# A change to a kernel

A Trainium2 kernel in raw Bass. Each change is traced through the code before it is run; then its result is given, and at the end why.

## The inputs

From the reference program:

~~~python
D_MODEL = 1024
BATCH = 1
SEQ = 128
DEPTH = 2
DEC_BATCH = 1
DEC_SEQ = 256
PAST_LEN = 128
GRID_W = 64
HEAD_DIM = 64
NA_HEADS = 4
NA_WIDTH = NA_HEADS * HEAD_DIM
NA_WIN_ROWS = 8
NA_WIN_COLS = 16
NA_QBLK_COLS = 16
NA_KBLK_COLS = NA_QBLK_COLS + NA_WIN_COLS
SC_WIDTH = 256
DA_HEADS = 4
DA_DIM = 64
DA_QK_WIDTH = 2 * DA_HEADS * DA_DIM
DA_V_WIDTH = DA_HEADS * 2 * DA_DIM
MIX_WIDTH = NA_WIDTH + SC_WIDTH + DA_V_WIDTH
IN_WIDTH = 3 * NA_WIDTH + 3 * SC_WIDTH + 2 * DA_QK_WIDTH + DA_V_WIDTH
IN_SPLITS = (NA_WIDTH, 2 * NA_WIDTH, 3 * NA_WIDTH,
             3 * NA_WIDTH + SC_WIDTH, 3 * NA_WIDTH + 2 * SC_WIDTH, 3 * NA_WIDTH + 3 * SC_WIDTH,
             3 * NA_WIDTH + 3 * SC_WIDTH + DA_QK_WIDTH, 3 * NA_WIDTH + 3 * SC_WIDTH + 2 * DA_QK_WIDTH)
QBLK = 128
ROPE_BASE = 10000.0
N_EXPERTS = 16
N_EXPERT_GROUPS = 4
EXPERTS_PER_GROUP = N_EXPERTS // N_EXPERT_GROUPS
TOP_K = 2
D_EXPERT = 256
DEEPNORM_ALPHA = (2 * DEPTH) ** 0.25
LN_EPS = 1e-5
def setup_inputs(seed: int = 0) -> dict:
    key = jax.random.key(seed)
    def nrm(i, shape, std):
        return jax.random.normal(jax.random.fold_in(key, i), shape, jnp.float32) * std
    D = D_MODEL
    return {
        "x_prompt": nrm(0, (BATCH, SEQ, D), 1.0),
        "x_sample": nrm(1, (DEC_BATCH, DEC_SEQ, D), 1.0),
        "cache_na_k": nrm(2, (DEC_BATCH, DEPTH, PAST_LEN, NA_HEADS, HEAD_DIM), 1.0),
        "cache_na_v": nrm(3, (DEC_BATCH, DEPTH, PAST_LEN, NA_HEADS, HEAD_DIM), 1.0),
        "cache_da_k": nrm(4, (DEC_BATCH, DEPTH, PAST_LEN, 2 * DA_HEADS, DA_DIM), 1.0),
        "cache_da_v": nrm(5, (DEC_BATCH, DEPTH, PAST_LEN, DA_HEADS, 2 * DA_DIM), 1.0),
        "c": nrm(6, (DEC_BATCH, D), 1.0),
        "c_ctx": nrm(7, (D,), 1.0),
        "w_mod": nrm(8, (DEPTH, D, 6 * D), 0.5 * D ** -0.5),
        "b_mod": nrm(9, (DEPTH, 6 * D), 0.02),
        "w_in": nrm(10, (DEPTH, D, IN_WIDTH), D ** -0.5),
        "na_rel_bias": nrm(11, (DEPTH, NA_HEADS, 2 * NA_WIN_ROWS - 1, 2 * NA_WIN_COLS - 1), 0.1),
        "sc_conv_w": nrm(12, (DEPTH, 3, SC_WIDTH), 3 ** -0.5),
        "sc_conv_b": nrm(13, (DEPTH, SC_WIDTH), 0.02),
        "da_lambda": nrm(14, (DEPTH, 4, DA_DIM), 0.1),
        "da_norm_g": 1.0 + nrm(15, (DEPTH, 2 * DA_DIM), 0.02),
        "w_out": nrm(16, (DEPTH, MIX_WIDTH, D), DEEPNORM_BETA * MIX_WIDTH ** -0.5),
        "ln1_g": 1.0 + nrm(17, (DEPTH, D), 0.02),
        "ln1_b": nrm(18, (DEPTH, D), 0.02),
        "w_router": nrm(19, (D, N_EXPERTS), D ** -0.5),
        "b_router": nrm(20, (N_EXPERTS,), 0.01),
        "moe_w1": nrm(21, (DEPTH, N_EXPERTS, D, D_EXPERT), D ** -0.5),
        "moe_w3": nrm(22, (DEPTH, N_EXPERTS, D, D_EXPERT), D ** -0.5),
        "moe_w2": nrm(23, (DEPTH, N_EXPERTS, D_EXPERT, D), DEEPNORM_BETA * D_EXPERT ** -0.5),
        "ln2_g": 1.0 + nrm(24, (DEPTH, D), 0.02),
        "ln2_b": nrm(25, (DEPTH, D), 0.02),
    }
def setup_inputs(seed=0):
    import zlib
    import numpy as np
    out = dict(_drawn_inputs(seed))
    spreads = {}
    factors = {'cache_na_k': 7.546,
     'cache_na_v': 6.631,
     'na_rel_bias': 64.0,
     'sc_conv_b': 30.94,
     'da_lambda': 4.216,
     'da_norm_g': 28.77,
     'b_router': 2.704}
    for name, (base, spread) in spreads.items():
        noise = np.random.default_rng([zlib.crc32(name.encode()), seed]).standard_normal(out[name].shape)
        drawn = base * np.exp(spread * noise) if base else spread * noise
        out[name] = __import__('jax').numpy.asarray(drawn.astype(out[name].dtype))
    for name, factor in factors.items():
        out[name] = (out[name] * factor).astype(out[name].dtype)
    return out
~~~

## The kernel

This version passes the check below. Parts that the changes do not touch are left out, as marked.

~~~python
from contextlib import ExitStack
import numpy as np
import concourse.bass as bass
from concourse import mybir
ALU = mybir.AluOpType
ACT = mybir.ActivationFunctionType
AX = mybir.AxisListType
F32 = mybir.dt.float32
BF16 = mybir.dt.bfloat16
U32 = mybir.dt.uint32
P = 128
D = 1024
KC = D // P
DEPTH = 2
TILES = 3
T = TILES * P
LAT = 2 * P
GRID_W = 64
DA_HEADS = 4
NA_HEADS = 4
DH = 64
E = 16
# ... lines 23 to 25 left out
PAIRS = E // 2
# ... lines 27 to 30 left out
ALPHA = (2 * DEPTH) ** 0.25
EPS = 1e-5
MASKED = -1.0e30
# ... lines 34 to 43 stand in the diff
PIECES = [("dak", 0), ("dak", 1), ("daq", 0), ("daq", 1), ("nak", 0), ("naq", 0),
# ... lines 45 to 47 left out
V_COL = {"dav": 0, "nav": 512}
# ... lines 49 to 52 left out
SLOT_BANK = {"A": 0, "B": 2, "C": 4, "D": 6, "E": 7}
STEPS = [("da", h, t) for h in range(DA_HEADS) for t in range(TILES)] + \
        [("na", h, t) for h in range(NA_HEADS) for t in range(TILES)]
# ... lines 56 to 62 stand in the diff
        for j in range(TILES if piece in V_COL else 2):
            jobs.append((("proj", proj), "BCA"[proj % 3]))
# ... lines 65 to 73 left out
    for i, (kind, h, t) in enumerate(STEPS):
# ... lines 75 to 78 left out
        jobs.append((("probT", i), "D"))
        if t == 0:
            jobs.append((("out", kind, h), "E"))
# ... lines 82 to 90 stand in the diff
        assert name not in plan, name
        plan[name] = (slot, turn[slot])
# ... lines 93 to 102 stand in the diff
        def sb(name, shape, dt=F32):
            return ctx.enter_context(nc.sbuf_tensor(name, shape, dt))
        def sem(name):
            return ctx.enter_context(nc.semaphore(name))
        big = sb("big", [P, RING * ITEM + 2 * TILES * D + 4608])
        ring = big[:, 0:RING * ITEM].rearrange("p (s n) -> p s n", s=RING)
# ... lines 109 to 116 left out
        cache = sb("cache", [P, 1536])
        bias = attn[:, 0:1536].rearrange("p (h s c) -> p h s c", h=NA_HEADS, s=6)
        probs = attn[:, 1536:3840].rearrange("p (b m k) -> p b m k", b=3, m=2)
        probT = attn[:, 3840:4608].rearrange("p (b k t) -> p b k t", b=2, k=3)
        mod2_b = attn[:, 0:4096].rearrange("p (c v d) -> p c v d", c=2, v=2)
# ... lines 122 to 128 stand in the diff
        convp = sb("convp", [P, 2, 4])
        lamv = sb("lamv", [P, 4, 64])
        lamc = sb("lamc", [P, 2])
        lams = sb("lams", [P, 8])
        gain = sb("gain", [P, P])
# ... lines 134 to 137 left out
        condT = sb("condT", [P, KC, 32])
# ... lines 139 to 163 left out
        psum = ctx.enter_context(nc.psum_tensor("psum", [P, 8, 512], F32))
# ... lines 165 to 171 left out
        h2 = shared[:, 0:3072].rearrange("p (t d) -> p t d", t=TILES)
# ... lines 173 to 183 left out
        arrived = [sem(f"arrived{s}") for s in range(RING)]
        ring_free = sem("ring_free")
        full = {s: sem(f"full_{s}") for s in SLOT_BANK}
        free = {s: sem(f"free_{s}") for s in SLOT_BANK}
        dve_done, act_done, pool_done = sem("dve_done"), sem("act_done"), sem("pool_done")
        const_in_s, x_in_s, layer_in_s = sem("const_in"), sem("x_in"), sem("layer_in")
        bmod_in_s = sem("bmod_in")
        ln_in_s = sem("ln_in")
        cond_exp, cond_ready = sem("cond_exp"), sem("cond_ready")
        constb_ready = sem("constb_ready")
        lam_dot, lam_exp = sem("lam_dot"), sem("lam_exp")
# ... lines 195 to 201 stand in the diff
        bias_ready = sem("bias_ready")
        max_ready, prob_ready, av_done = sem("max_ready"), sem("prob_ready"), sem("av_done")
        ms_ready, rms_ready, on_ready, mix_sc = sem("ms_ready"), sem("rms_ready"), sem("on_ready"), sem("mix_sc")
        h2_ready, h2_stored = sem("h2_ready"), sem("h2_stored")
        mask_ready, sel_ready, sidx_ready = sem("mask_ready"), sem("sel_ready"), sem("sidx_ready")
        table_ready = sem("table_ready")
        pair_done = sem("pair_done")
        expert_in = [sem(f"expert_in{q}") for q in range(BUFS)]
        xg_in, gcol_ready = sem("xg_in"), sem("gcol_ready")
        xT_full, xT_ready, up_full, up_exp, hid_ready, hidT_full, hidT_ready, down_full, yo_ready, yo_stored = (
            sem(n) for n in ("xT_full", "xT_ready", "up_full", "up_exp", "hid_ready", "hidT_full", "hidT_ready",
                             "down_full", "yo_ready", "yo_stored"))
        filled = sem("filled")
        silu_step = sem("silu_step")
        pick_in = [sem(f"pick_in{i}") for i in range(6)]
        x_out = sem("x_out")
        def bank(name, n=1):
            b = SLOT_BANK[plan[name][0]]
            return psum[:, b:b + n, :] if n > 1 else psum[:, b, :]
        def claim(eng, L, name):
            slot, turn = plan[name]
            eng.wait_ge(free[slot], L * turns[slot] + turn + 1)
        def produced(ins, name):
            ins.then_inc(full[plan[name][0]], 1)
        def await_product(eng, L, name):
            slot, turn = plan[name]
            eng.wait_ge(full[slot], L * turns[slot] + turn + 1)
        def read_out(ins, name):
            ins.then_inc(free[plan[name][0]], 1)
# ... lines 231 to 236 stand in the diff
                at[0] = 0
                eng.sem_clear(done)
            def link(ins):
                at[0] += 1
# ... lines 241 to 246 stand in the diff
        def stop_here(eng, name):
            eng.sem_inc(passed[name], 1)
# ... lines 249 to 262 stand in the diff
                for r in range(E):
                    q = r % BUFS
                    if r >= BUFS:
                        sp.wait_ge(pair_done, L * PAIRS + ((r - BUFS) // 2 + 2))
# ... lines 267 to 271 left out
                    with sp.Else():
                        sp.sem_inc(expert_in[q], 16)
# ... lines 274 to 280 stand in the diff
                for k in range(n):
# ... lines 282 to 288 stand in the diff
                        ins = pe.matmul(bank(("mod", v))[32 * g:32 * g + 32, 0:256], condT[:, k, :],
                                        w[g][:, k, :], start=(k == 0), stop=(k == KC - 1),
                                        skip_group_check=True)
# ... lines 292 to 297 stand in the diff
                src = kT[:, c, :] if c < 4 else qT[:, c - 4, :]
                ins = pe.matmul(bank(("rope", c))[:, 0:LAT], swap, src[:, P:P + LAT], start=True, stop=True)
                produced(ins, ("rope", c))
            def score(L, i):
                kind, h, t = STEPS[i]
                claim(pe, L, ("score", i))
                if i == 0:
                    pe.wait_ge(roped, L * 8 + 8)
                    await_read(pe, L, "cacheT")
# ... lines 307 to 318 left out
            def values(kind, h, t, kc):
                w, col = (P, P * h) if kind == "da" else (DH, 512 + DH * h)
# ... lines 321 to 325 left out
            def prob_transposes(L, i):
                kind, h, t = STEPS[i]
# ... lines 328 to 330 left out
            def attend(L, i):
                kind, h, t = STEPS[i]
# ... lines 333 to 353 left out
            def out_proj(L, t):
                name = ("y", t)
                if t == 0:
                    for h in range(DA_HEADS):
                        await_read(pe, L, ("mixT", h))
                        await_read(pe, L, ("out", "na", h))
                    pe.wait_ge(mix_sc, 2 * L + 2)
                claim(pe, L, name)
                y = bank(name, 2).rearrange("p a b -> p (a b)")
                for n in range(4):
                    w = item(L, W_OUT0 + n).rearrange("p (k n) -> p k n", k=KC)
                    for k in range(KC):
                        ins = pe.matmul(y[:, 256 * n:256 * n + 256], mix[:, k, t * P:(t + 1) * P], w[:, k, :],
                                        start=(k == 0), stop=(k == KC - 1), skip_group_check=True)
                    if t == 2:
                        ins.then_inc(ring_free, 1)
                if t == 2:
                    pe.drain().then_inc(full[plan[name][0]], 1)
                else:
                    produced(ins, name)
            def router(L, t):
                pe.wait_ge(h2_ready, 3 * L + t + 1)
                claim(pe, L, ("h2T", t))
                transposes(("h2T", t), KC, lambda k: h2[:, t, :].rearrange("p (a k) -> p a k", k=KC)[:, :, k])
                await_read(pe, L, ("h2T", t))
                claim(pe, L, ("logit", t))
                for k in range(KC):
                    ins = pe.matmul(bank(("logit", t))[:, 0:E], hT[:, k, t * P:(t + 1) * P], routw[:, k, :],
                                    start=(k == 0), stop=(k == KC - 1))
                produced(ins, ("logit", t))
            def expert_block(i, w):
# ... lines 385 to 405 left out
                for n in range(2):
                    for k in range(2):
                        for h in range(2):
                            ins = pe.matmul(psC[HALF * h:HALF * h + HALF, 512 * n:512 * n + 512],
                                            hidT[:, k * P + HALF * h:k * P + HALF * h + HALF],
                                            w[h][:, 2 * DE * KC + D * k + 512 * n:2 * DE * KC + D * k + 512 * n + 512],
                                            start=(k == 0), stop=(k == 1), skip_group_check=True)
                ins.then_inc(down_full, 1)
            for s in SLOT_BANK:
# ... lines 415 to 429 stand in the diff
                    transposes(("hT", t), KC, lambda k: xn[:, t, :].rearrange("p (a k) -> p a k", k=KC)[:, :, k])
# ... lines 431 to 433 left out
                for n, (piece, half_n) in enumerate(PIECES):
                    w = item(L, W_IN0 + n).rearrange("p (k n) -> p k n", k=KC)
                    jobs = TILES if piece in V_COL else 2
# ... lines 437 to 464 left out
                for i, (kind, h, t) in enumerate(STEPS):
# ... lines 466 to 471 left out
                    if mixes < DA_HEADS and i == 3 * mixes + 2 + MIX_DELAY:
                        pe.wait_ge(on_ready, 4 * L + mixes + 1)
# ... lines 474 to 485 stand in the diff
                for t in range(TILES):
# ... lines 487 to 503 left out
                with pe.Fori(0, PAIRS // 2) as two:
                    for odd in range(2):
# ... lines 506 to 513 left out
                        pe.drain().then_inc(pair_done, 1)
        @block.scalar
        def _(act):
            restart, link = chain(act, act_done)
            copy = ACT.Copy
            def normalise(L, n, src, dst):
                act.wait_ge(rstd_ready, 12 * L + n + 1)
                act.activation(dst, src, ACT.Identity, scale=lnv[:, n % 3, 1:2],
                               bias=lnv[:, n % 3, 2:3]).then_inc(xn_ready, 1)
# ... lines 523 to 533 stand in the diff
            act.sem_inc(yo_stored, 16)
            act.sem_inc(state_out, 16)
            with act.Fori(0, DEPTH) as L:
                restart()
                for t in range(TILES):
                    normalise(L, t, x[:, t, :], xn[:, t, :])
                    if t == 0:
                        await_product(act, L, "cacheT")
# ... lines 542 to 551 stand in the diff
                for piece, half_n in PIECES:
                    for j in range(TILES if piece in V_COL else 2):
                        name = ("proj", proj)
                        await_product(act, L, name)
                        if piece in V_COL:
                            col = V_COL[piece] + 256 * half_n
# ... lines 558 to 572 left out
                def exps(i):
                    kind, h, t = STEPS[i]
# ... lines 575 to 584 left out
                def probT_out(i):
                    kind, h, t = STEPS[i]
# ... lines 587 to 595 left out
                for i, (kind, h, t) in enumerate(STEPS):
# ... lines 597 to 607 stand in the diff
                        await_product(act, L, name)
                        if kind == "da":
# ... lines 610 to 621 left out
                def h2T_out(t):
                    name = ("h2T", t)
                    await_product(act, L, name)
                    read_out(act.activation(hT[:, :, t * P:(t + 1) * P],
                                            bank(name, 2).rearrange("p a (b q) -> p (a b) q", q=P), copy), name)
                    act.wait_ge(h2_ready, 3 * L + t + 1)
                    act.dma_start(h2_d[t * P:(t + 1) * P, :], h2[:, t, :]).then_inc(h2_stored, 16)
                def logit_exps(t):
# ... lines 630 to 640 stand in the diff
                count = act.value_load(tabu[0:1, T_COUNT:T_COUNT + 1], min_val=1, max_val=BLOCKS)
                with act.Fori(0, count) as j:
# ... lines 643 to 659 left out
            for t in range(TILES):
                act.wait_ge(gained, 6 * (DEPTH - 1) + 3 + t + 2)
                act.dma_start(y_prompt if t == 0 else y_sample[(t - 1) * P:t * P, :], x[:, t, :]).then_inc(x_out, 16)
            act.wait_ge(x_out, 48)
            act.wait_ge(state_out, 64 * DEPTH + 16)
        @block.vector
        def _(dve):
            restart, link = chain(dve, dve_done)
            tt, ts, stt = dve.tensor_tensor, dve.tensor_scalar, dve.scalar_tensor_tensor
            def norm_stats(L, n, src):
                for half_n in range(2):
                    ins = dve.bn_stats(stats[:, n % 3, half_n, :], src[:, 512 * half_n:512 * half_n + 512])
                    link(ins)
# ... lines 673 to 691 stand in the diff
            dve.tensor_copy(constb[:, 3 * P:3 * P + 6], const[:, C_TOK:C_TOK + 6]).then_inc(constb_ready, 1)
            dve.wait_ge(cond_exp, 1)
            link(ts(conds[:, 1, :, :], conds[:, 0, :, :], 1.0, None, ALU.add))
            link(dve.reciprocal(conds[:, 0, :, :], conds[:, 1, :, :]))
# ... lines 696 to 701 stand in the diff
                for t in range(TILES):
                    dve.wait_ge(gained, 6 * L + 1) if t == 0 else None
                    norm_stats(L, t, x[:, t, :])
                dve.wait_ge(layer_in_s, (L + 1) * 16 * 6)
# ... lines 706 to 715 stand in the diff
                    c = min(t, 1)
                    for k in range(KC):
# ... lines 718 to 720 left out
                for c in range(8):
# ... lines 722 to 727 left out
                    tt(src, src, wide[:, 0:LAT], ALU.add).then_inc(roped, 1)
# ... lines 729 to 733 left out
                def row_max(i):
                    kind, h, t = STEPS[i]
# ... lines 736 to 799 left out
                def residual(t, tmp):
                    ins = stt(x[:, t, :], x[:, t, :], ALPHA, tmp, ALU.mult, ALU.add)
# ... lines 802 to 821 stand in the diff
                    return rt[:, n, :].rearrange("p (g j) -> p g j", j=4)
# ... lines 823 to 834 left out
                for t in range(TILES):
                    await_read(dve, L, ("logit", t))
# ... lines 837 to 855 left out
                link(dve.tensor_copy(v16(10), bank("place")[:, 0:TILES * E]))
                tokens = rt[:, 15, 0:E]
                read_out(dve.tensor_copy(tokens, bank("place")[:, TILES * E:TILES * E + E]), "place")
# ... lines 859 to 943 left out
                with dve.Fori(0, count) as j:
                    i = j + first
                    dve.wait_ge(up_exp, i + 1)
                    ts(silu, silu, 1.0, None, ALU.add).then_inc(silu_step, 1)
# ... lines 948 to 950 left out
                    tt(silu, silu, psD[:, 0:DE], ALU.mult).then_inc(silu_step, 1)
# ... lines 952 to 968 stand in the diff
            def rstd(L, n):
                pool.wait_ge(stats_ready, 12 * L + n + 1)
                b = n % 3
                link(pool.tensor_tensor(lnv[:, b, 0:1], mv[:, b, 1:2], half[:, 3:4], ALU.add))
# ... lines 973 to 1006 stand in the diff
                                   .broadcast_to([P, 6 * NA_HEADS, GRID_W]), ALU.add).then_inc(bias_ready, 1)
                with pool.If(L < 1):
                    pool.wait_ge(ln_in_s, 16)
                    pool.dma_start(moe_d.rearrange("(b p) d -> p b d", p=P),
                                   ln_b[:, 0:1, :].broadcast_to([P, BLOCKS, D])).then_inc(filled, 16)
                    pool.wait_ge(filled, 16)
# ... lines 1013 to 1032 stand in the diff
                stop_here(pool, "pool")
                first = pool.value_load(tabu[0:1, T_FIRST:T_FIRST + 1], min_val=1, max_val=BLOCKS * DEPTH + 1)
                count = pool.value_load(tabu[0:1, T_COUNT:T_COUNT + 1], min_val=1, max_val=BLOCKS)
                with pool.Fori(0, count) as j:
                    i = j + first
                    pool.wait_ge(xT_full, i)
                    pool.tensor_copy(gcol[:, :], gidx[:, bass.ds(j, 1)]).then_inc(gcol_ready, 1)
                    pool.wait_ge(gcol_ready, i + 1)
                    stop_here(pool, "pool")
                    pool.indirect_dma_start(xg, None, h2_d[:, :],
                                            bass.IndirectOffsetOnAxis(gcol[:, 0:1], 0)).then_inc(xg_in, 16)
                pool.wait_ge(yo_stored, (first + count) * 16)
                stop_here(pool, "pool")
                for t in range(TILES):
                    for a in range(2):
# ... lines 1048 to 1057 stand in the diff
    c[:, C_ID:C_ID + P] = np.eye(P)
# ... lines 1059 to 1084 left out
def _experts(w1, w3, w2):
    up = np.concatenate([w1.reshape(DEPTH, E, P, KC, DE), w3.reshape(DEPTH, E, P, KC, DE)], axis=4)
# ... lines 1087 to 1106 stand in the diff
    col = np.clip(np.arange(GRID_W)[None, None, :] - p % GRID_W + 15, 0, 30)
    return np.ascontiguousarray(rel[:, :, row, col].transpose(0, 2, 1, 3, 4))
def kernel(x_prompt, x_sample, cache_na_k, cache_na_v, cache_da_k, cache_da_v, c, c_ctx,
# ... lines 1110 to 1115 left out
    cache = np.concatenate([a(cache_da_k)[0].reshape(DEPTH, P, 512), a(cache_na_k)[0].reshape(DEPTH, P, 256),
# ... lines 1117 to 1119 left out
    ins = {
# ... lines 1121 to 1128 left out
        "lambda_init": np.array([[v, 1.0 - v] for v in lam_init], np.float32),
        "da_gain": a(da_norm_g),
# ... lines 1131 to 1137 stand in the diff
    outs = {"y_prompt": (P, D), "y_sample": (LAT, D), "new_na_k": (DEPTH, P, 256), "new_na_v": (DEPTH, P, 256),
            "new_da_k": (DEPTH, P, 512), "new_da_v": (DEPTH, P, 512)}
# ... lines 1140 to 1147 left out
~~~

## The check

Each version is built for the chip and then run in the instruction-level simulator with its race detector on. The run must end, and the outputs must be finite and agree with the reference within bounds. A version can fail by a data race, a semaphore race, a deadlock, NaN or inf, wrong values, a read of memory that it has not written, or a refusal by the build. The simulator fills memory that was never written with NaN and refuses most reads of bytes that still belong to an earlier tile. The race detector takes semaphore waits and drains, with what follows from them, as order. Queue order serves between TensorE's matmuls and transposes, except in the row-tile case below; on another engine it does not order a compute instruction's write after an earlier compute instruction's read, whatever the distance. It also counts as data races, when nothing orders them, two engines on one PSUM bank and 32-partition quadrant, reads included; two matmuls from different row tiles of one tiling mode into one bank and quadrant; and two Pool instructions in which different Q7 cores both read or both write the same 16 partitions, the cores being counted from each operand's start partition. A wait on an engine's compute instruction covers its earlier compute instructions. Most reads of SBUF or PSUM bytes last written under another tensor's name are refused, padding included.

## Change 1, to the kernel above

~~~diff
--- before.py
+++ after.py
@@ -34,10 +34,7 @@
 RING = 8
 ITEM = 2048
 N_MOD = 6
-MODS = [4 * v for v in range(2)] + [20 + 4 * v for v in range(4)]
-W_IN0 = 8
-W_OUT0 = 36
-ITEMS = 40
+W_IN0, MODS0, W_OUT0, NEXT0, ITEMS = 0, 12, 28, 32, 40
 T_FIRST, T_LAST, T_ACTIVE, T_COUNT, T_START, T_BLOCKS, T_WHO = 0, 1, 2, 3, 4, 12, 20
 KCH = {"dak": 0, "nak": 4}
 QCH = {"daq": 0, "naq": 4, "scc": 6, "scx": 8, "scb": 10}
@@ -56,7 +53,7 @@
 N_STEPS = len(STEPS)
 MIX_DELAY = 4
 def psum_plan():
-    jobs = [("cacheT", "A"), (("mod", 0), "D"), (("mod", 1), "E")]
+    jobs = [("cacheT", "A")]
     jobs += [(("hT", t), "BCA"[t]) for t in range(TILES)]
     proj = 0
     for piece, half in PIECES:
@@ -82,9 +79,10 @@
         if mixes < DA_HEADS and i == 3 * mixes + 2 + MIX_DELAY:
             jobs.append((("mixT", mixes), "D"))
             mixes += 1
-    jobs += [(("y", 0), "A"), (("y", 1), "B"), (("h2T", 0), "C"), (("logit", 0), "D"),
-             (("y", 2), "A"), (("h2T", 1), "B"), (("logit", 1), "E"),
-             (("h2T", 2), "C"), (("logit", 2), "D"), ("place", "E")]
+    jobs += [(("y", t), "ABC"[t]) for t in range(TILES)]
+    for t in range(TILES):
+        jobs += [(("h2T", t), "ABC"[t]), (("logit", t), "DED"[t])]
+    jobs.append(("place", "E"))
     jobs.append(("index", "D"))
     turn, plan = {s: 0 for s in SLOT_BANK}, {}
     for name, slot in jobs:
@@ -93,10 +91,10 @@
         turn[slot] += 1
     return plan, turn
 def hybrid_step_kernel(nc, walls, experts_in, x_in, cond_in, cache_in, bias_in, conv_in, lam_in, lamc_in, gain_in,
-                       ln_in, router_in, brouter_in, bmod_in, const_in,
+                       ln_in, router_in, brouter_in, bmod_in, bmod1_in, const_in,
                        y_prompt, y_sample, new_na_k, new_na_v, new_da_k, new_da_v):
     plan, turns = psum_plan()
-    mod_d = nc.dram_tensor("mod_rows", [2, N_MOD, D], F32, kind="Internal").ap()
+    mod_d = nc.dram_tensor("mod_rows", [2, 4, D], F32, kind="Internal").ap()
     h2_d = nc.dram_tensor("h2_rows", [T, D], F32, kind="Internal").ap()
     moe_d = nc.dram_tensor("moe_rows", [BLOCKS * P, D], F32, kind="Internal").ap()
     with ExitStack() as ctx:
@@ -122,7 +120,8 @@
         gate_b = sb("gate_b", [P, 2, D])
         ln_b = sb("ln_b", [P, 2, D])
         wide = sb("wide", [P, 1280])
-        mrow = sb("mrow", [P, N_MOD, 256])
+        mrow = sb("mrow", [P, 4, 256])
+        bmod1 = sb("bmod1", [P, DEPTH, 2, KC])
         modT = sb("modT", [P, 2, 2, KC])
         const = sb("const", [P, N_KEPT])
         constb = sb("constb", [P, 4 * P + 8], BF16)
@@ -195,7 +194,7 @@
         stats_ready, rstd_ready, xn_ready = sem("stats_ready"), sem("rstd_ready"), sem("xn_ready")
         gained = sem("gained")
         mrow_ready, mod_stored = sem("mrow_ready"), sem("mod_stored")
-        mod_loaded = sem("mod_loaded")
+        mod1_full, mod1_biased, mod1_ready = sem("mod1_full"), sem("mod1_biased"), sem("mod1_ready")
         gate1_in, mod2_in, gate2_in = sem("gate1_in"), sem("mod2_in"), sem("gate2_in")
         roped = sem("roped")
         kout_ready, state_out = sem("kout_ready"), sem("state_out")
@@ -231,6 +230,8 @@
         def await_read(eng, L, name):
             slot, turn = plan[name]
             eng.wait_ge(free[slot], L * turns[slot] + turn + 2)
+        def before_last(L):
+            return L.with_bounds(min_val=0, max_val=DEPTH - 2)
         def chain(eng, done):
             at = [0]
             def restart():
@@ -241,6 +242,7 @@
                 ins.then_inc(done, 1)
                 eng.wait_ge(done, at[0])
             return restart, link
+        ps_mod1 = psum[:, 7, 480:512].rearrange("p (v k c) -> p v k c", v=2, c=2)
         psA, psB, psC, psD = (psum[:, 0:2, :].rearrange("p a b -> p (a b)"), psum[:, 2, :],
                               psum[:, 4:6, :].rearrange("p a b -> p (a b)"), psum[:, 6, :])
         passed = {e: sem(f"passed_{e}") for e in ("sp", "pe", "act", "pool")}
@@ -249,14 +251,23 @@
         block = ctx.enter_context(nc.Block())
         @block.sync
         def _(sp):
+            for s in range(RING):
+                sp.dma_start(ring[:, s, :], walls[s]).then_inc(arrived[s], 16)
             with sp.Fori(0, DEPTH) as L:
                 sp.wait_ge(pair_done, L * PAIRS + 1)
-                for s in range(RING):
-                    sp.dma_start(ring[:, s, :], walls[L * ITEMS + s]).then_inc(arrived[s], 16)
-                with sp.Fori(1, ITEMS // RING) as turn:
+                stop_here(sp, "sp")
+                with sp.If(L > 0):
+                    for s in pick_in:
+                        sp.wait_ge(s, L * 16)
+                    stop_here(sp, "sp")
+                def fill(L, turn):
                     for s in range(RING):
-                        sp.wait_ge(ring_free, L * ITEMS + turn * RING + (s - RING + 1))
-                        sp.dma_start(ring[:, s, :], walls[L * ITEMS + turn * RING + s]).then_inc(arrived[s], 16)
+                        sp.wait_ge(ring_free, L * ITEMS + turn * RING + (s + 1))
+                        sp.dma_start(ring[:, s, :], walls[(L * ITEMS + RING) + turn * RING + s]).then_inc(arrived[s], 16)
+                with sp.Fori(0, NEXT0 // RING) as turn:
+                    fill(L, turn)
+                with sp.If(L < DEPTH - 1):
+                    fill(before_last(L), NEXT0 // RING)
                 sp.wait_ge(table_ready, L + 1)
                 stop_here(sp, "sp")
                 active = sp.value_load(tabu[0:1, T_ACTIVE:T_ACTIVE + 1], min_val=1, max_val=E)
@@ -274,7 +285,7 @@
         @block.tensor
         def _(pe):
             def item(L, j):
-                pe.wait_ge(arrived[j % RING], (L * (ITEMS // RING) + (j // RING + 1)) * 16)
+                pe.wait_ge(arrived[j % RING], (L * (ITEMS // RING) + (j // RING + 2)) * 16)
                 return ring[:, j % RING, :]
             def transposes(name, n, src):
                 out = bank(name, 2).rearrange("p a b -> p (a b)") if n > 4 else bank(name)
@@ -282,7 +293,7 @@
                     ins = pe.transpose(out[:, k * P:(k + 1) * P], src(k), ident)
                 produced(ins, name)
             def mod_vector(L, v):
-                w = [item(L, MODS[v] + g).rearrange("p (k n) -> p k n", k=KC) for g in range(4)]
+                w = [item(L, MODS0 + 4 * (v - 2) + g).rearrange("p (k n) -> p k n", k=KC) for g in range(4)]
                 claim(pe, L, ("mod", v))
                 for k in range(KC):
                     for g in range(4):
@@ -292,6 +303,19 @@
                         if k == KC - 1:
                             ins.then_inc(ring_free, 1)
                 pe.drain().then_inc(full[plan[("mod", v)][0]], 1)
+            def first_mods(items):
+                for v in range(2):
+                    for n in range(4):
+                        w = items(4 * v + n).rearrange("p (c k n) -> p c k n", c=2, k=KC)
+                        for c in range(2):
+                            for k in range(KC):
+                                ins = pe.matmul(ps_mod1[:, v, 2 * n + c, :], w[:, c, k, :], condT[:, k, 0:2],
+                                                start=(k == 0), stop=(k == KC - 1), skip_group_check=True)
+                        ins.then_inc(ring_free, 1)
+                pe.drain().then_inc(mod1_full, 1)
+            def first_item(j):
+                pe.wait_ge(arrived[j], 16)
+                return ring[:, j, :]
             def rope(L, c):
                 await_read(pe, L, ("proj", c))
                 claim(pe, L, ("rope", c))
@@ -415,15 +439,14 @@
                 pe.sem_inc(free[s], 1)
             for s in (pair_done, xT_full, up_full, hidT_full, down_full):
                 pe.sem_inc(s, 1)
-            pe.wait_ge(const_in_s, 80)
+            pe.wait_ge(const_in_s, 96)
             pe.wait_ge(cond_ready, 2)
             pe.wait_ge(constb_ready, 4)
+            first_mods(first_item)
             with pe.Fori(0, DEPTH) as L:
                 pe.wait_ge(layer_in_s, (L + 1) * 16 * 6)
                 claim(pe, L, "cacheT")
                 transposes("cacheT", 6, lambda c: cache[:, c * P:(c + 1) * P])
-                for v in range(2):
-                    mod_vector(L, v)
                 for t in range(TILES):
                     pe.wait_ge(xn_ready, 12 * L + t + 1)
                     claim(pe, L, ("hT", t))
@@ -474,12 +497,13 @@
                         claim(pe, L, ("mixT", mixes))
                         transposes(("mixT", mixes), 3, lambda k: on[:, k, :])
                         mixes += 1
-                out_proj(L, 0)
-                out_proj(L, 1)
-                router(L, 0)
-                out_proj(L, 2)
-                router(L, 1)
-                router(L, 2)
+                for t in range(TILES):
+                    out_proj(L, t)
+                for t in range(TILES):
+                    router(L, t)
+                with pe.If(L < DEPTH - 1):
+                    pe.wait_ge(mod1_ready, L + 1)
+                    first_mods(lambda j: item(L, NEXT0 + j))
                 pe.wait_ge(mask_ready, L + 1)
                 claim(pe, L, "place")
                 place = bank("place")
@@ -523,11 +547,12 @@
             for t in range(TILES):
                 act.dma_start(x[:, t, :], x_in[t]).then_inc(x_in_s, 16)
             act.dma_start(condv[:, :, :], cond_in).then_inc(const_in_s, 16)
+            act.dma_start(bmod1[:, :, :, :], bmod1_in).then_inc(const_in_s, 16)
             act.dma_start(const[:, :], const_in[:, 0:N_KEPT]).then_inc(const_in_s, 16)
             act.dma_start(wide[:, 0:2 * P], const_in[:, N_KEPT:N_CONST]).then_inc(const_in_s, 16)
             act.dma_start(routw[:, :, :], router_in).then_inc(const_in_s, 16)
             act.dma_start(broute[:, :], brouter_in.partition_broadcast(P)).then_inc(const_in_s, 16)
-            act.wait_ge(const_in_s, 80)
+            act.wait_ge(const_in_s, 96)
             act.activation(conds[:, 0, :, :], condv[:, :, :], ACT.Exp, scale=-1.0).then_inc(cond_exp, 1)
             for s in (xT_ready, up_exp, hidT_ready, yo_ready):
                 act.sem_inc(s, 1)
@@ -542,10 +567,6 @@
                         read_out(act.activation(kT[:, :, 384:512],
                                                 bank("cacheT", 2).rearrange("p a b -> p (a b)")[:, 0:768]
                                                 .rearrange("p (c t) -> p c t", c=6), copy), "cacheT")
-                        act.wait_ge(mrow_ready, N_MOD * L + 2)
-                        for c in range(2):
-                            act.dma_start(mod_d[c, 0:2, :].rearrange("v (g n) -> g v n", g=4),
-                                          mrow[c:c + 97:32, 0:2, :]).then_inc(mod_stored, 16)
                 act.wait_ge(lam_dot, 2 * L + 2)
                 act.activation(lams[:, 2:4], lams[:, 0:2], ACT.Exp).then_inc(lam_exp, 1)
                 proj = 0
@@ -597,11 +618,10 @@
                     if i + 1 < N_STEPS:
                         exps(i + 1)
                     if kind == "da" and t == 2:
-                        v = 2 + h
-                        act.wait_ge(mrow_ready, N_MOD * L + v + 1)
+                        act.wait_ge(mrow_ready, 4 * L + h + 1)
                         for c in range(2):
-                            act.dma_start(mod_d[c, v, :].rearrange("(g n) -> g n", g=4),
-                                          mrow[c:c + 97:32, v, :]).then_inc(mod_stored, 16)
+                            act.dma_start(mod_d[c, h, :].rearrange("(g n) -> g n", g=4),
+                                          mrow[c:c + 97:32, h, :]).then_inc(mod_stored, 16)
                     probT_out(i)
                     if t == 2:
                         name = ("out", kind, h)
@@ -630,11 +650,22 @@
                     name = ("logit", t)
                     await_product(act, L, name)
                     read_out(act.activation(rt[:, 0, t * E:(t + 1) * E], bank(name)[:, 0:E], ACT.Exp, scale=-1.0), name)
-                for t in range(TILES):
+                def post_norm(t):
                     normalise(L, 3 + 2 * t, x[:, t, :], x[:, t, :])
+                def pre_norm(t):
                     normalise(L, 4 + 2 * t, x[:, t, :], h2[:, t, :])
-                    h2T_out(t)
-                    logit_exps(t)
+                post_norm(0)
+                pre_norm(0)
+                post_norm(1)
+                pre_norm(1)
+                h2T_out(0)
+                post_norm(2)
+                logit_exps(0)
+                h2T_out(1)
+                pre_norm(2)
+                logit_exps(1)
+                h2T_out(2)
+                logit_exps(2)
                 act.wait_ge(table_ready, L + 1)
                 stop_here(act, "act")
                 first = act.value_load(tabu[0:1, T_FIRST:T_FIRST + 1], min_val=1, max_val=BLOCKS * DEPTH + 1)
@@ -673,19 +704,20 @@
                 dve.bn_aggr(mv[:, n % 3, :], stats[:, n % 3, :, :].rearrange("p a b -> p (a b)")).then_inc(stats_ready, 1)
             def mod_out(L, v):
                 name = ("mod", v)
-                if v == 0:
+                if v == 2:
                     dve.wait_ge(bmod_in_s, 64 * (L + 1))
                 await_product(dve, L, name)
-                link(tt(mrow[:, v, :], bank(name)[:, 0:256], mrow[:, v, :], ALU.add))
+                link(tt(mrow[:, v - 2, :], bank(name)[:, 0:256], mrow[:, v - 2, :], ALU.add))
                 dve.sem_inc(free[plan[name][0]], 1)
                 dve.sem_inc(mrow_ready, 1)
             link(dve.memset(tab[:, :], 1.0))
             dve.sem_inc(hid_ready, 1)
+            dve.sem_inc(gained, 1)
             dve.sem_inc(silu_step, 3)
             link(dve.memset(condT[:, :, :], 0.0))
             link(dve.memset(half[:, 0:3], -0.5))
             dve.memset(half[:, 3:4], EPS).then_inc(cond_ready, 1)
-            dve.wait_ge(const_in_s, 80)
+            dve.wait_ge(const_in_s, 96)
             dve.tensor_copy(constb[:, 0:P], wide[:, 0:P]).then_inc(constb_ready, 1)
             dve.memset(constb[:, P:2 * P], 1.0).then_inc(constb_ready, 1)
             dve.tensor_copy(constb[:, 2 * P:3 * P], wide[:, P:2 * P]).then_inc(constb_ready, 1)
@@ -696,6 +728,13 @@
             tt(condT[:, :, 0:2], condv[:, :, :].rearrange("p c k -> p k c"),
                conds[:, 0, :, :].rearrange("p c k -> p k c"), ALU.mult).then_inc(cond_ready, 1)
             dve.wait_ge(constb_ready, 4)
+            def first_mods_out(layer, b):
+                dve.wait_ge(mod1_full, layer + 1)
+                for c in range(2):
+                    ins = tt(modT[:, c, :, :], ps_mod1[:, :, :, c], b, ALU.add)
+                ins.then_inc(mod1_biased, 1)
+                dve.wait_ge(mod1_biased, layer + 1)
+                ts(modT[:, :, 1, :], modT[:, :, 1, :], 1.0, None, ALU.add).then_inc(mod1_ready, 1)
             dve.wait_ge(x_in_s, 48)
             with dve.Fori(0, DEPTH) as L:
                 restart()
@@ -706,10 +745,9 @@
                 link(tt(wide[:, 0:128].rearrange("p (a b) -> p a b", a=2), lamv[:, 0:3:2, :], lamv[:, 1:4:2, :], ALU.mult))
                 for a in range(2):
                     dve.tensor_reduce(lams[:, a:a + 1], wide[:, 64 * a:64 * a + 64], AX.X, ALU.add).then_inc(lam_dot, 1)
-                mod_out(L, 0)
-                mod_out(L, 1)
-                dve.wait_ge(mod_loaded, (L + 1) * 16 * 4)
-                link(ts(modT[:, :, 1, :], modT[:, :, 1, :], 1.0, None, ALU.add))
+                with dve.If(L < 1):
+                    first_mods_out(0, bmod1[:, 0, :, :])
+                dve.wait_ge(mod1_ready, L + 1)
                 for t in range(TILES):
                     name = ("hT", t)
                     await_product(dve, L, name)
@@ -802,20 +840,36 @@
                     link(ins)
                 dve.wait_ge(gate1_in, 16 * (L + 1))
                 dve.wait_ge(mod2_in, 16 * (L + 1))
-                for t in range(TILES):
+                def gain_bias(t):
+                    link(tt(x[:, t, :], x[:, t, :], ln_b[:, 0, :], ALU.mult))
+                    link(tt(x[:, t, :], x[:, t, :], ln_b[:, 1, :], ALU.add))
+                    dve.sem_inc(gained, 1)
+                def first_residual(t):
                     name = ("y", t)
-                    c = min(t, 1)
                     await_product(dve, L, name)
-                    ins = tt(wide[:, 0:D], bank(name, 2).rearrange("p a b -> p (a b)"), gate_b[:, c, :], ALU.mult)
+                    ins = tt(wide[:, 0:D], bank(name, 2).rearrange("p a b -> p (a b)"), gate_b[:, min(t, 1), :], ALU.mult)
                     read_out(ins, name)
                     await_read(dve, L, name)
                     residual(t, wide[:, 0:D])
                     norm_stats(L, 3 + 2 * t, x[:, t, :])
-                    dve.wait_ge(gained, 6 * L + t + 2)
+                def first_gain(t):
+                    dve.wait_ge(xn_ready, 12 * L + 4 + 2 * t)
+                    gain_bias(t)
                     norm_stats(L, 4 + 2 * t, x[:, t, :])
+                def modulate(t):
                     dve.wait_ge(xn_ready, 12 * L + 5 + 2 * t)
-                    link(stt(h2[:, t, :], mod2_b[:, c, 1, :], 1.0, h2[:, t, :], ALU.add, ALU.mult))
-                    tt(h2[:, t, :], h2[:, t, :], mod2_b[:, c, 0, :], ALU.add).then_inc(h2_ready, 1)
+                    link(stt(h2[:, t, :], mod2_b[:, min(t, 1), 1, :], 1.0, h2[:, t, :], ALU.add, ALU.mult))
+                    tt(h2[:, t, :], h2[:, t, :], mod2_b[:, min(t, 1), 0, :], ALU.add).then_inc(h2_ready, 1)
+                dve.wait_ge(ln_in_s, (2 * L + 1) * 16)
+                first_residual(0)
+                first_gain(0)
+                modulate(0)
+                first_residual(1)
+                first_gain(1)
+                first_residual(2)
+                modulate(1)
+                first_gain(2)
+                modulate(2)
                 def v16(n):
                     return rt[:, n, :]
                 def v44(n):
@@ -952,17 +1006,28 @@
                     dve.wait_ge(silu_step, i * 3 + 3)
                     dve.wait_ge(hidT_full, i)
                     tt(hid, silu, psD[:, DE:2 * DE], ALU.mult).then_inc(hid_ready, 1)
-                dve.wait_ge(gate2_in, 16 * (L + 1))
-                for t in range(TILES):
-                    c = min(t, 1)
+                with dve.If(L < DEPTH - 1):
+                    first_mods_out(L + 1, bmod1[:, bass.ds(before_last(L) + 1, 1), :, :].rearrange("p u v k -> p (u v) k"))
+                def combine(t):
                     a, b = fetched[2 * t], fetched[2 * t + 1]
                     dve.wait_ge(pick_in[2 * t], 16 * (L + 1))
                     dve.wait_ge(pick_in[2 * t + 1], 16 * (L + 1))
                     link(ts(a, a, gates[:, 0, t:t + 1], None, ALU.mult))
                     link(stt(a, b, gates[:, 1, t:t + 1], a, ALU.mult, ALU.add))
-                    link(tt(a, a, gate_b[:, c, :], ALU.mult))
+                    link(tt(a, a, gate_b[:, min(t, 1), :], ALU.mult))
                     residual(t, a)
                     norm_stats(L, 9 + t, x[:, t, :])
+                def second_gain(t):
+                    dve.wait_ge(xn_ready, 12 * L + 10 + t)
+                    gain_bias(t)
+                dve.wait_ge(gate2_in, 16 * (L + 1))
+                dve.wait_ge(ln_in_s, (2 * L + 2) * 16)
+                combine(0)
+                combine(1)
+                second_gain(0)
+                combine(2)
+                second_gain(1)
+                second_gain(2)
         @block.gpsimd
         def _(pool):
             restart, link = chain(pool, pool_done)
@@ -973,34 +1038,26 @@
                 link(pool.tensor_tensor(lnv[:, b, 1:2], lnv[:, b, 0:1], half[:, 0:1], ALU.pow))
                 pool.tensor_scalar(lnv[:, b, 2:3], mv[:, b, 0:1], lnv[:, b, 1:2], -1.0, ALU.mult, ALU.mult)\
                     .then_inc(rstd_ready, 1)
-            def apply_gain(L, n, t):
-                pool.wait_ge(xn_ready, 12 * L + n + 1)
-                link(pool.tensor_tensor(x[:, t, :], x[:, t, :], ln_b[:, 0, :], ALU.mult))
-                pool.tensor_tensor(x[:, t, :], x[:, t, :], ln_b[:, 1, :], ALU.add).then_inc(gained, 1)
+            def layer_loads(l):
+                pool.dma_start(cache[:, :], cache_in[l]).then_inc(layer_in_s, 16)
+                pool.dma_start(convp[:, :, :], conv_in[l]).then_inc(layer_in_s, 16)
+                pool.dma_start(lamv[:, :, :], lam_in[l].partition_broadcast(P)).then_inc(layer_in_s, 16)
+                pool.dma_start(lamc[:, :], lamc_in[l].partition_broadcast(P)).then_inc(layer_in_s, 16)
+                pool.dma_start(gain[:, :], gain_in[l].partition_broadcast(P)).then_inc(layer_in_s, 16)
+                pool.dma_start(bias[:, :, :, :], bias_in[l]).then_inc(layer_in_s, 16)
+                for g in range(4):
+                    pool.dma_start(mrow[32 * g:32 * g + 32, :, :], bmod_in[l, g].partition_broadcast(32)).then_inc(bmod_in_s, 16)
             pool.wait_ge(cond_ready, 1)
-            pool.wait_ge(const_in_s, 80)
-            pool.sem_inc(gained, 1)
+            pool.wait_ge(const_in_s, 96)
+            layer_loads(0)
             pool.sem_inc(gcol_ready, 1)
             with pool.Fori(0, DEPTH) as L:
                 restart()
                 pool.wait_ge(gained, 6 * L + 1)
-                pool.wait_ge(state_out, 64 * L + 16)
-                pool.dma_start(cache[:, :], cache_in[L]).then_inc(layer_in_s, 16)
-                pool.dma_start(convp[:, :, :], conv_in[L]).then_inc(layer_in_s, 16)
-                pool.dma_start(lamv[:, :, :], lam_in[L].partition_broadcast(P)).then_inc(layer_in_s, 16)
-                pool.dma_start(lamc[:, :], lamc_in[L].partition_broadcast(P)).then_inc(layer_in_s, 16)
-                pool.dma_start(gain[:, :], gain_in[L].partition_broadcast(P)).then_inc(layer_in_s, 16)
-                pool.dma_start(bias[:, :, :, :], bias_in[L]).then_inc(layer_in_s, 16)
+                stop_here(pool, "pool")
                 pool.dma_start(ln_b[:, :, :], ln_in[L, 0:2].partition_broadcast(P)).then_inc(ln_in_s, 16)
-                for g in range(4):
-                    pool.dma_start(mrow[32 * g:32 * g + 32, :, :], bmod_in[L, g].partition_broadcast(32)).then_inc(bmod_in_s, 16)
                 for t in range(TILES):
                     rstd(L, t)
-                pool.wait_ge(mod_stored, (L * 10 + 2) * 16)
-                stop_here(pool, "pool")
-                for c in range(2):
-                    for v in range(2):
-                        pool.dma_start(modT[:, c, v, :], mod_d[c, v, :].rearrange("(p k) -> p k", k=KC)).then_inc(mod_loaded, 16)
                 pool.wait_ge(layer_in_s, (L + 1) * 16 * 6)
                 flat = bias[:, :, :, :].rearrange("p h s c -> p (h s) c")
                 pool.tensor_tensor(flat, flat, const[:, C_MASK:C_MASK + GRID_W].rearrange("p (u c) -> p u c", u=1)
@@ -1013,20 +1070,18 @@
                 for h in range(DA_HEADS):
                     pool.wait_ge(ms_ready, 4 * L + h + 1)
                     pool.tensor_tensor(msr[:, 2, :], msr[:, 1, :], half[:, 0:3], ALU.pow).then_inc(rms_ready, 1)
-                pool.wait_ge(mod_stored, (L * 10 + 10) * 16)
+                pool.wait_ge(mod_stored, (L + 1) * 8 * 16)
                 stop_here(pool, "pool")
-                pool.dma_start(gate_b[:, :, :], mod_d[:, 2, :].partition_broadcast(P)).then_inc(gate1_in, 16)
+                pool.dma_start(gate_b[:, :, :], mod_d[:, 0, :].partition_broadcast(P)).then_inc(gate1_in, 16)
                 pool.wait_ge(av_done, N_STEPS * (L + 1))
                 stop_here(pool, "pool")
-                pool.dma_start(mod2_b[:, :, :, :], mod_d[:, 3:5, :].partition_broadcast(P)).then_inc(mod2_in, 16)
-                pool.wait_ge(ln_in_s, (2 * L + 1) * 16)
-                for t in range(TILES):
-                    rstd(L, 3 + 2 * t)
-                    apply_gain(L, 3 + 2 * t, t)
-                    rstd(L, 4 + 2 * t)
+                pool.dma_start(mod2_b[:, :, :, :], mod_d[:, 1:3, :].partition_broadcast(P)).then_inc(mod2_in, 16)
+                for n in range(3, 9):
+                    rstd(L, n)
                 pool.wait_ge(h2_ready, 3 * L + 3)
+                stop_here(pool, "pool")
                 pool.dma_start(ln_b[:, :, :], ln_in[L, 2:4].partition_broadcast(P)).then_inc(ln_in_s, 16)
-                pool.dma_start(gate_b[:, :, :], mod_d[:, 5, :].partition_broadcast(P)).then_inc(gate2_in, 16)
+                pool.dma_start(gate_b[:, :, :], mod_d[:, 3, :].partition_broadcast(P)).then_inc(gate2_in, 16)
                 pool.wait_ge(h2_stored, 16 * 3 * (L + 1))
                 await_read(pool, L, "index")
                 pool.wait_ge(table_ready, L + 1)
@@ -1048,10 +1103,13 @@
                         pool.indirect_dma_start(fetched[2 * t + a], None, moe_d[:, :],
                                                 bass.IndirectOffsetOnAxis(ridx[:, a, t:t + 1], 0))\
                             .then_inc(pick_in[2 * t + a], 16)
-                pool.wait_ge(ln_in_s, (2 * L + 2) * 16)
+                with pool.If(L < DEPTH - 1):
+                    pool.wait_ge(state_out, 64 * (L + 1) + 16)
+                    pool.wait_ge(pair_done, (L + 1) * PAIRS + 1)
+                    stop_here(pool, "pool")
+                    layer_loads(before_last(L) + 1)
                 for t in range(TILES):
                     rstd(L, 9 + t)
-                    apply_gain(L, 9 + t, t)
 def _constants():
     c = np.zeros((P, N_CONST), np.float32)
     p = np.arange(P)
@@ -1087,20 +1145,24 @@
     down = w2.reshape(DEPTH, E, 2, P, D).transpose(0, 1, 3, 2, 4)
     return np.concatenate([up.reshape(DEPTH, E, P, -1), down.reshape(DEPTH, E, P, -1)], axis=3).reshape(DEPTH * E, P, EXPERT)
 def _weights(w_mod, w_in, w_out):
-    walls = np.empty((DEPTH, ITEMS, P, ITEM), np.float32)
+    walls = np.empty((DEPTH * ITEMS, P, ITEM), np.float32)
     for l in range(DEPTH):
-        m = w_mod[l].reshape(P, KC, N_MOD, 4, 256)
-        for v in range(N_MOD):
+        at = RING + l * ITEMS
+        m = w_mod[l].reshape(P, KC, N_MOD, D)
+        for v in range(2):
+            chunks = m[:, :, v].reshape(P, KC, P, 4, 2).transpose(3, 0, 4, 1, 2).reshape(4, P, ITEM)
+            walls[at - RING + 4 * v:at - RING + 4 * v + 4] = chunks
+        for v in range(2, N_MOD):
             for g in range(4):
-                walls[l, MODS[v] + g] = m[:, :, v, g, :].reshape(P, ITEM)
+                walls[at + MODS0 + 4 * (v - 2) + g] = m[:, :, v, 256 * g:256 * g + 256].reshape(P, ITEM)
         wi = w_in[l].reshape(P, KC, -1)
         for n, (piece, half) in enumerate(PIECES):
             col = PIECE_COL[piece] + 256 * half
-            walls[l, W_IN0 + n] = wi[:, :, col:col + 256].reshape(P, ITEM)
+            walls[at + W_IN0 + n] = wi[:, :, col:col + 256].reshape(P, ITEM)
         wo = w_out[l].reshape(KC, P, D)
         for n in range(4):
-            walls[l, W_OUT0 + n] = wo[:, :, 256 * n:256 * n + 256].transpose(1, 0, 2).reshape(P, ITEM)
-    return walls.reshape(DEPTH * ITEMS, P, ITEM)
+            walls[at + W_OUT0 + n] = wo[:, :, 256 * n:256 * n + 256].transpose(1, 0, 2).reshape(P, ITEM)
+    return walls
 def _local_bias(rel):
     p = np.arange(P)[:, None, None]
     row = np.arange(6)[None, :, None] + np.where(p < 64, 5, 4)
@@ -1131,7 +1193,8 @@
         "ln": np.stack([a(ln1_g), a(ln1_b), a(ln2_g), a(ln2_b)], axis=1),
         "w_router": a(w_router).reshape(P, KC, E),
         "b_router": a(b_router),
-        "b_mod": a(b_mod).reshape(DEPTH, N_MOD, 4, 256).transpose(0, 2, 1, 3),
+        "b_mod": a(b_mod).reshape(DEPTH, N_MOD, 4, 256)[:, 2:].transpose(0, 2, 1, 3),
+        "b_mod_first": a(b_mod).reshape(DEPTH, N_MOD, P, KC)[:, :2].transpose(2, 0, 1, 3),
         "constants": _constants(),
     }
     ins = {k: np.ascontiguousarray(v) for k, v in ins.items()}
~~~

### Trace

1. Hunks in diff order.
 - Constants: `W_IN0, MODS0, W_OUT0, NEXT0, ITEMS = 0, 12, 28, 32, 40`.
 - Plan: mods 0 and 1 leave slots D and E; y, h2T go to A, B, C; logits to D, E, D.
 - `mod_d` and `mrow` shrink to 4 rows; `bmod1` is new; `mod_loaded` gives way to `mod1_full/biased/ready`.
 - `ps_mod1` is bank 7, columns 480 to 511.
 - SP: ring prefilled before the loop, `fill` per turn, a wait on `pick_in`.
 - PE: `first_mods` before the loop and after the routers.
 - ACT: six constant DMAs, reordered norms, `mod_d` rows by `h`.
 - DVE: gains move here from Pool, `first_mods_out`, reordered tails.
 - Pool: `layer_loads` before the loop and at the end of layer 0.
 - Host: `walls`, `b_mod` and `b_mod_first` packing.

2. Do ring counts agree? Prefill gives `arrived` 16. Layer 0, item 0 waits (0+0+2)*16 = 32, turn 0's fill. Item 31 waits (3+2)*16 = 80. NEXT0 items wait 96: prefill, four turns and the extra turn. Layer 1, item 0 waits (5+2)*16 = 112, the seventh DMA. For reuse, layer 0 turn 0 waits `ring_free` s+1, given by pre-loop item s. Turn 4 waits 33+s, when item 24+s is released (8+24+s+1). Layer 1 turn 0 waits 41+s, the release of item NEXT0+s. Consumption is 12 pieces, 16 mods, 4 out items, 8 next items, which is 40. All meet exactly.

3. Are the `walls` rows right? Layer l starts at 8+40l; its first-mod rows sit at 40l to 40l+7. Turn 4 in layer 0 reads 0+8+32+s = 40+s, layer 1's chunks. The last row is 48+31 = 79 of 80. The guard `sp.If(L < DEPTH - 1)` keeps that turn to L=0, and `before_last(L)` bounds the index there. In bounds.

4. Is the transposed mod product right? The chunk reshape splits d = 8p + 2n + c, then lays out (n, in, c, k, p). `ps_mod1[:, v, 2 * n + c, :]` therefore holds k' = 2n+c on partition p, matching the old `(p k)` layout of `modT`; `b_mod_first` is [P, DEPTH, 2, KC], the same. The operands are [128,128] stationary and [128,2] moving, output two fp32 columns; 2*8*2 = 32 columns fit. The Trainium skill's PSUM page says `first_mm` clears bits over the bank and leaves data, so 16 consecutive finished groups do not spoil one another, nor does `place` in columns 0 to 63 spoil columns 480 on.

5. Can `first_mods` in the loop collide with a reader in bank 7? ACT reads `("logit", 1)` there, and PE's block waits only on `mod1_ready` and, in `item`, on `arrived`. But `router(L, 2)` earlier did `await_read(pe, L, ("h2T", t))`, and ACT issues `logit_exps(1)` before `h2T_out(2)`; a wait on a compute instruction covers that engine's earlier compute instructions. Ordered. Logit 2 is in bank 6.

6. DVE reads `ps_mod1` at the end of layer 0: can PE write bank 7 then? The printed expert tensors use banks 0-1, 2, 4-5 and 6. Layer 1 begins with cacheT in A and hT in B, C, A. Later work needs hT modulated by DVE, which follows `first_mods_out` in DVE order. Layer 0's pre-loop product is protected alike: DVE reads it before its hT loop. Slots for mods 2 to 5 lie in omitted lines; their ring items come after the pieces.

7. Are `modT` writes ordered? The two `tt` write separate c; the wait on `mod1_biased` (1, then 2) covers both before the in-place add. Earlier hT reads of `modT` are on DVE, and many `link` waits intervene before the second writing. Layer L waits `mod1_ready` L+1. PE waits 1 before producing the second `mod1_full`, so no increment is ambiguous.

8. Norm schedule. ACT's xn order is n = 3, 4, 5, 6, 7, 8: post0, pre0, post1, pre1, post2, pre2. DVE stats order is the same, and Pool runs 3 to 8. `first_gain(1)` waits 12L+6 = post1, `modulate(1)` 12L+7 = pre1, `first_gain(2)` 12L+8 = post2, `modulate(2)` 12L+9. Is there a cycle? ACT's post_norm(2) needs y2, which PE makes before any router; h2T_out(0) needs only modulate(0). Router 2's claim of D needs logit_exps(0), ahead of pre_norm(2). No cycle appears.

9. Reuse of n%3: stats 6 rewrites `mv[0]` after DVE saw xn for n=5, hence rstd 5 and 3 done. rstd(6) rewrites `lnv[0]` after stats 6, hence after normalise(3). For n=7 and n=8 the waits on 6 and 8 do likewise. Closed.

10. `gained`: 1 initially, 6 per layer. Pool's layer 1 wait is 7, all gains and combines of layer 0, so `ln_b` and later `gate_b` may be refilled. ACT's final waits are 11, 12, 13: 1+6+3+t+1. Each `sem_inc` follows a `link` wait. DVE's new `ln_in_s` waits, (2L+1)*16 and (2L+2)*16, match the loads; the second load follows `h2_ready`, after all three first gains.

11. Early `layer_loads` replace loads that came after `gained`. Readers: cache by PE and the state DMAs (`state_out` 80 waited); `mrow` DMAs by `mod_stored` (8 per layer, 128 waited); the rest feed products PE consumed before `pair_done` 9. `bias` overlaps `mod2_b`, read before h2; the expert weights and `yo` are covered by `pair_done` and `yo_stored`. Where `fetched` lies is in omitted lines.

12. Early loading lets PE run layer 1's cacheT into banks 0-1 sooner. Is an expert reader of psA still active? The expert block's waits are omitted. The hT transposes into B, C and A wait on `xn_ready` of layer 1, after ACT's and DVE's layer 0 work. Nothing printed shows an open reader.

13. Removed waits: ACT's mrow wait and Pool's `mod_loaded` chain go with the DMA they guarded. `mrow_ready` counts 4 per layer, `4 * L + h + 1`. `const_in_s` 96 is six DMAs. SP's `pick_in` wait at layer 1 is 16, reached by layer 0's picks, which do not need SP again. Expert loads still follow `table_ready`, after `place`, which is queued behind `first_mods`.

14. Weighing: no fault is met in the printed lines. The riskiest access is `first_mods` writing bank 7 beside ACT's logit reads, closed by `await_read(pe, L, ("h2T", t))` for t=2. The remainder of the doubt lies in aliasing and expert waits left out. The forecast is a pass.

Verdict before the run: it passes the check (chance of passing: 75 in 100).

### Result

The version passed the check.

## Why change 1 passed

A near version deadlocked:

~~~text
DeadlockException: Deadlock detected!
simulate(): machine quiescent with 44 timeline(s) still parked — deadlock:
  core 0 I-2465: parked on SemWait { wait: SyncWait { sync_type: semaphore, id: 109, ant_name: Some("full_A"), wait_mode: sem_ge_reg, wait_value: None, wait_reg: Some("Activation_tmp_2462") }, receive_overhead_ns: 8 }
  core 0 I-3133: parked on SemWait { wait: SyncWait { sync_type: semaphore, id: 119, ant_name: Some("dve_done"), wait_mode: sem_ge_imm, wait_value: Some(9), wait_reg: None }, receive_overhead_ns: 7 }
[cut]
~~~

From that version to this one:

~~~diff
--- before.py
+++ after.py
@@ -195,5 +195,5 @@
         gained = sem("gained")
         mrow_ready, mod_stored = sem("mrow_ready"), sem("mod_stored")
-        mod1_full, mod1_ready = sem("mod1_full"), sem("mod1_ready")
+        mod1_full, mod1_biased, mod1_ready = sem("mod1_full"), sem("mod1_biased"), sem("mod1_ready")
         gate1_in, mod2_in, gate2_in = sem("gate1_in"), sem("mod2_in"), sem("gate2_in")
         roped = sem("roped")
@@ -256,4 +256,5 @@
             with sp.Fori(0, DEPTH) as L:
                 sp.wait_ge(pair_done, L * PAIRS + 1)
+                stop_here(sp, "sp")
                 with sp.If(L > 0):
                     for s in pick_in:
@@ -732,5 +733,6 @@
                 for c in range(2):
                     ins = tt(modT[:, c, :, :], ps_mod1[:, :, :, c], b, ALU.add)
-                link(ins)
+                ins.then_inc(mod1_biased, 1)
+                dve.wait_ge(mod1_biased, layer + 1)
                 ts(modT[:, :, 1, :], modT[:, :, 1, :], 1.0, None, ALU.add).then_inc(mod1_ready, 1)
             dve.wait_ge(x_in_s, 48)
~~~

The riskiest line is the wait between the two adds and the in-place `ts` on `modT`, since `first_mods_out` runs under `dve.If`. From the code, `link` does `at[0] += 1` once when the kernel is built and waits for `dve_done` to reach that number, while `dve_done` counts at run time after `restart` clears it each layer. A `link` in a branch that is skipped leaves every later target in that layer one too high.

The near version had `link(ins)` there. Before it, layer start gives 3 × 2 links from `norm_stats` and one from the `lamv` product, so 7. Its link is 8, and the next one after the branch waits for 9. In layer 1 `dve.If(L < 1)` is not taken, so that later link brings `dve_done` to 8 only. The message shows an instruction parked on `dve_done` with `wait_value: Some(9)`, which fits; the layer is likely 1, since the message does not name it. The park on `full_A` is likely a consequence.

This version counts on `mod1_biased` with `dve.wait_ge(mod1_biased, layer + 1)`. The adds run once per layer index, before the loop's first use and again in layer 0's tail, so 1 and 2 are reached, and no skipped branch counts.

On a chip. No chip run of this version is shown, and a pass in the simulator leaves that open.

The trace in hindsight. Step 7 decided it: it shows `mod1_biased` reaching 1 then 2 and covering both adds. It did not ask why a plain `link` would fail under `dve.If`, which is what the near run exposes, so the main risk was closed without being named.

Step 8 has false words: "h2T_out(0) needs only modulate(0)". PE issues all three `out_proj` calls before `router(L, 0)`, so it also needs `out_proj(2)`; no cycle follows, as that step's preceding words place y2 before any router.

The run settles the doubts of steps 11 and 12 for the simulator. Those steps rested on left-out lines: where `fetched` lies and the waits of the expert block.

To carry over. When code moves under a run-time `If`, check each helper in it that counts in Python at build time, such as `link`: a skipped branch leaves later waits above what the semaphore reaches. Use a semaphore whose target follows the runs of that code, as `mod1_biased` does.
